# A change to a kernel

A Trainium2 kernel in raw Bass. Each change is traced through the code before it is run; then its result is given, and at the end why.

## The inputs

From the reference program:

~~~python
D_MODEL = 1024
BATCH = 1
SEQ = 256
DEPTH = 1
GRID_W = 64
CTX_LEN = 256
N_MIXERS = 2
MIXER_GDN = 0
MIXER_POOL = 1
N_DIRS = 2
GDN_HEADS = 8
GDN_HEAD_DIM = 128
GDN_KEY_DIM = GDN_HEADS * GDN_HEAD_DIM
GDN_VALUE_DIM = GDN_HEADS * GDN_HEAD_DIM
GDN_QKV_DIM = 2 * GDN_KEY_DIM + GDN_VALUE_DIM
GDN_AB_DIM = N_DIRS * 2 * GDN_HEADS
GDN_PROJ_DIM = GDN_QKV_DIM + GDN_VALUE_DIM + GDN_AB_DIM
CONV_W = 5
CHUNK = 64
POOL_WINDOWS = (2, 4, 8, 16)
POOL_GROUPS = len(POOL_WINDOWS)
POOL_GROUP_DIM = D_MODEL // POOL_GROUPS
N_EXPERTS = 16
EC_CAPACITY_FACTOR = 2
D_EXPERT = 2048
N_MOD = 6
RMS_EPS = 1e-6
DEPTH_2 = 2
Q_BLOCK = 128
D_RNN = 1024
N_RNN_BLOCKS = 8
RNN_BLOCK = D_RNN // N_RNN_BLOCKS
CONV_WIDTH = 4
LRU_C = 8.0
N_HEADS = 16
HEAD_DIM = 64
D_ATTN = N_HEADS * HEAD_DIM
D_FF = 2816
EPS = 1e-6
N_BRANCH = 2
OFF_LRU_X = 0
OFF_LRU_G = OFF_LRU_X + D_RNN
OFF_Q = OFF_LRU_G + D_RNN
OFF_K = OFF_Q + D_ATTN
OFF_V = OFF_K + D_ATTN
OFF_F = OFF_V + D_ATTN
def setup_inputs(seed=0):
    out = dict(first_inputs(seed))
    for name, value in second_inputs(seed + 1).items():
        if name != "x":
            out[name + "_2"] = value
    return out
def setup_inputs(seed=0):
    import zlib
    import numpy as np
    out = dict(_drawn_inputs(seed))
    spreads = {}
    factors = {'ctx': 4.091,
     'c_ctx': 8.0,
     'b_mod': 2.801,
     'norm_mix_g': 8.0,
     'norm_ffn_g': 8.0,
     'gdn_o_gain': 8.0,
     'g_ffn1_2': 4.462,
     'g_mix_2': 4.825,
     'b_gate_2': 8.0,
     'conv_b_2': 2.822,
     'b_a_2': 26.841,
     'b_x_2': 8.0,
     'g_q_2': 8.0,
     'g_k_2': 8.0,
     'g_ffn2_2': 5.088}
    for name, (base, spread) in spreads.items():
        noise = np.random.default_rng([zlib.crc32(name.encode()), seed]).standard_normal(out[name].shape)
        drawn = base * np.exp(spread * noise) if base else spread * noise
        out[name] = __import__('jax').numpy.asarray(drawn.astype(out[name].dtype))
    for name, factor in factors.items():
        out[name] = (out[name] * factor).astype(out[name].dtype)
    return out
~~~

## The kernel

This version passes the check below. Parts that the changes do not touch are left out, as marked.

~~~python
import math
from contextlib import ExitStack
import concourse.bass as bass
from concourse import mybir
ALU = mybir.AluOpType
ACT = mybir.ActivationFunctionType
F32 = mybir.dt.float32
AX_X = mybir.AxisListType.X
P = 128
D = 1024
KC = D // P
T = 256
NT = T // P
# ... lines 14 to 19 left out
NRE = 10
# ... lines 21 to 23 left out
LAYERS = 2
FF = 2816
FC = FF // P
AH = 16
HD = 64
LRU_C = 8.0
C_ID = 0
# ... lines 31 to 45 left out
        self.sem = {n: ctx.enter_context(nc.semaphore(f"{stage}_{n}")) for n in per_turn}
        self.made = {n: 0 for n in per_turn}
    def next(self, name):
        self.made[name] += 1
        return self.sem[name]
    def value(self, turn, name, count):
        return turn * self.per[name] + count
# ... lines 53 to 58 left out
        self.sem = {n: ctx.enter_context(nc.semaphore(f"{stage}_{n}")) for n in per_turn}
        self.made = {n: 0 for n in per_turn}
    def next(self, name):
        self.made[name] += 1
        return self.sem[name]
    def at(self, turn, name, count=None):
# ... lines 65 to 68 left out
def first_block_mixer(nc, env, ctx, tiles):
    a = env.inputs
    def sb(name, shape):
        return tiles.enter_context(nc.sbuf_tensor(name, shape, F32))
# ... lines 73 to 75 left out
    ring = env.ring
    ps = env.ps
# ... lines 78 to 83 left out
    uT = sb("uT", [P, KC, 2 * T])
# ... lines 85 to 90 left out
    gl = sb("gate_log", [P, 4, 32])
# ... lines 92 to 118 left out
    S, W, vs, vn = (space[:, 2048 + 512 * n:2560 + 512 * n].rearrange("p (x c) -> p x c", x=4) for n in range(4))
    Y = space[:, 4096:6144].rearrange("p (u c) -> p u c", u=16)
    X = space[:, 6144:7168].rearrange("p (u c) -> p u c", u=16)
# ... lines 122 to 133 left out
    fs_out = nc.dram_tensor("blocks_out", (4, 2, 64, 1024), F32, kind="Internal").ap()
# ... lines 135 to 165 left out
    env.mix = pr
    env.oT = oT
    env.s_wo = s_wo
    env.s_h1 = s_h1
    env.s_hp = s_hp
    env.mixer_sems = [*rt.sem.values(), *hd.sem.values(), *pr.sem.values(), s_vec, s_x, s_ab, s_mod, *s_w, *s_wo, s_fsw, s_fsr, s_inw, s_xl, s_yl, s_h1, s_hp]
# ... lines 172 to 176 left out
    def blocks_loaded(eng, p, which):
        to, s_in, wide = ((X, s_xl, 2), (Y, s_yl, 4))[which]
        for d in range(2):
            src = fs_out[p, d if which == 0 else 1 - d, 32 * d:32 * d + 32].rearrange("(u b) (i j) -> b i u j", b=4, i=32)
# ... lines 181 to 185 left out
    def sync(sp):
        for n in (2, 3, 0, 1):
            src = a["ctx"] if n < 2 else a["x"]
# ... lines 189 to 192 left out
        at = 0
# ... lines 194 to 272 left out
    def tensor(pe):
# ... lines 274 to 294 left out
        pe.wait_ge(pre.sem["xn"], 4)
# ... lines 296 to 437 left out
        def levels(p):
            hb, par = last_head(p), p % 2
# ... lines 440 to 487 left out
        def scan(p):
            hb, par = last_head(p), p % 2
# ... lines 490 to 588 left out
    def scalar(act):
# ... lines 590 to 596 left out
            act.wait_ge(pre.sem["xsum"], t + 1)
# ... lines 598 to 632 left out
        def head(h, between):
            par, hh = h // 2 % 2, h % 2
# ... lines 635 to 672 left out
        def pair(p):
            hb, par = last_head(p), p % 2
# ... lines 675 to 740 left out
    def vector(dve):
# ... lines 742 to 749 left out
        dve.wait_ge(pre.sem["xsum"], 4)
# ... lines 751 to 758 left out
            nc.vector.tensor_scalar(xrow[:, t, :], xrow[:, t, :], stat[:, 0, t:t + 1], None, ALU.mult).then_inc(pre.next("xn"), 1)
# ... lines 760 to 795 left out
        def unit_cols(h):
            got("length", h)
            par, hh = h // 2 % 2, h % 2
# ... lines 799 to 810 left out
        def v_rows(h):
            par, hh = h // 2 % 2, h % 2
# ... lines 813 to 827 left out
        def blocks(h):
            par, hh = h // 2 % 2, h % 2
# ... lines 830 to 835 left out
        def products_kept(h):
            par, hh = h // 2 % 2, h % 2
# ... lines 838 to 847 left out
        def pair(p):
            hb, par = last_head(p), p % 2
# ... lines 850 to 872 left out
                        nc.vector.tensor_copy(S[:, x, :], ps[4 + x][:, 0:P]).then_inc(pr.next("S"), 1)
                    else:
                        nc.vector.scalar_tensor_tensor(S[:, x, :], S[:, x, :], gtexp[:, 2 * p + hh, d, t:t + 1], ps[4 + x][:, 0:P], ALU.mult, ALU.subtract).then_inc(pr.next("S"), 1)
# ... lines 876 to 1003 left out
EXPERT_SLABS = len(GATE_UP_DOWN)
# ... lines 1005 to 1013 left out
def first_block_moe(nc, env, ctx, tiles):
    a = env.inputs
    def sb(name, shape):
        return tiles.enter_context(nc.sbuf_tensor(name, shape, F32))
    const, ring, ps, hT, modT, vec = env.const, env.ring, env.ps, env.hT, env.modT, env.vec
# ... lines 1019 to 1021 left out
    GC = D // G
# ... lines 1023 to 1043 left out
    hid = beats[:, 0:512]
# ... lines 1045 to 1052 left out
    env.m_h2 = pre.sem["m_h2"]
    env.lvecs = ex.sem["lvecs"]
# ... lines 1055 to 1080 left out
    def sync(sp):
        rows = layer_rows()
        for e in range(EXPERTS):
            for i in range(NR if e == 0 else 0, EXPERT_SLABS):
# ... lines 1085 to 1087 left out
                src = expert_slab(env, e, i)
# ... lines 1089 to 1091 left out
                if 1 <= e <= 3 and rows:
                    to, src = rows.pop(0)
# ... lines 1094 to 1098 left out
    def tensor(pe):
# ... lines 1100 to 1161 left out
        first = pick[:, :, 0:4, :].rearrange("p t e s -> p t (e s)")
# ... lines 1163 to 1171 left out
        def column_groups(i, kk, out, x, cols, first, last):
            for c in range(G):
                ins = nc.tensor.matmul(out[32 * c:32 * c + 32, 0:cols], x, slot_of((q * EXPERT_SLABS + i) % NRE).rearrange("p (k n) -> p k n", k=2 if cols == 512 else 4)[:, kk, c * cols:(c + 1) * cols],
                                       start=first, stop=last, skip_group_check=True)
            return ins
        for q in range(EXPERTS):
            x = xg[:, q // 4 % 2, :, q % 4 * CAP:(q % 4 + 1) * CAP]
            if q % 4 in (1, 2) and q + 4 < EXPERTS:
                half = q % 4 - 1
                pe.wait_ge(ex.sem["pickg"], q // 4 + 1)
                for k in range(4 * half, 4 * half + 4):
                    ins = chosen(ps[2][:, (k % 4) * P:(k % 4 + 1) * P], k, pickg)
                ins.then_inc(ex.next("xg_ps"), 1)
            if q == EXPERTS - 1:
                pe.wait_ge(s_rows, 16 * 28)
                for l in range(LAYERS):
                    ins = nc.tensor.transpose(ps[2][:, l * P:l * P + NVL], env.rows[0:NVL, l, :], const[0:NVL, C_ID, 0:NVL])
                ins.then_inc(ex.next("lvecs_ps"), 1)
            for i, (kind, j) in enumerate(GATE_UP_DOWN):
                n = q * EXPERT_SLABS + i
                pe.wait_ge(env.full[n % NRE], 16 * ((n % NRE < EARLY_MOD) + n // NRE + 1))
                if kind == "d":
                    if j == 0:
                        pe.wait_ge(ex.sem["gsel"], q + 1)
                        for t in range(NT):
                            ins = nc.tensor.transpose(ps[3][:, 256 + t * P:256 + (t + 1) * P], gsel[:, t].rearrange("p g s -> p (g s)"), ident)
# ... lines 1198 to 1203 left out
                        for c in range(4):
                            ins = nc.tensor.transpose(ps[2][:, c * P:(c + 1) * P], hid[:, c:512:4], ident)
                        ins.then_inc(ex.next("hidT_ps"), 1)
                        pe.wait_ge(ex.sem["hidT"], q + 1)
                    for kk in range(4):
                        ins = column_groups(i, kk, ps[3], hidT[:, kk, 32 * j:32 * j + 32], GC, j == 0 and kk == 0, j == 3 and kk == 3)
                else:
                    for kk in range(2):
                        ins = column_groups(i, kk, ps[0 if kind == "g" else 1], x[:, 2 * j + kk, :], 512, j == 0 and kk == 0, j == 3 and kk == 1)
# ... lines 1213 to 1215 left out
            for half in range(2):
                for g in range(G):
                    ins = nc.tensor.matmul(ps[4 + g][:, half * T:(half + 1) * T], ys[32 * g:32 * g + 32, half * P:(half + 1) * P], gpT[32 * g:32 * g + 32, :],
# ... lines 1219 to 1221 left out
        for half in range(2):
# ... lines 1223 to 1336 left out
        env.weighted = weighted
# ... lines 1338 to 1369 left out
V_FFN, V_MIX, V_BG, V_CW, V_CB, V_BA, V_BX, V_LAM, V_GQ, V_GK, V_BF, NVL = (0, 96), 8, 16, 32, 64, 72, 80, 88, 104, 105, 106, 107
def layer_slab(env, layer, i):
    name, how, at, n = LAYER_PLAN[i]
# ... lines 1373 to 1378 left out
def layer_slot(i):
    return (FIRST_SLOT + i) % NR
def layer_prefetch(nc, env, sp):
    for i in range(NR):
        sp.wait_ge(env.slab_free, EARLY_MOD + EXPERTS * EXPERT_SLABS - NRE + i + 1 if i < NR - FIRST_SLOT else SLABS_BEFORE - NR + i + 1)
        env.load(sp, layer_slot(i), layer_slab(env, 0, i))
def second_block(nc, env, out, ctx):
    def sb(name, shape):
        return ctx.enter_context(nc.sbuf_tensor(name, shape, F32))
    const, ring, ps, hT, vec = env.const, env.ring, env.ps, env.hT, env.vec
# ... lines 1389 to 1391 left out
    lam = sb("lru_softplus", [P, 5, KC])
    uT = sb("layer_uT", [P, KC, T])
    hid = sb("ffn_hidden", [P, FC, T])
    gates = hid[:, 0:16, :]
    Sx = hid[:, 16:22, :].rearrange("p a b -> p (a b)").rearrange("p (b h c) -> p b h c", b=2, h=2)
    qn = sb("qnT", [P, KC, T])
    kn = sb("knT", [P, KC, T])
    vtok = sb("v_tokens", [P, NT, D])
    xr = sb("lru_x", [P, KC, T])
    r = sb("lru_r", [P, KC, T])
    ig = sb("lru_i", [P, KC, T])
    la = xr
    gl = sb("lru_gelu", [P, KC, T])
    ug = gl
    sqn = r
    sqb = r[:].rearrange("p (b n) t -> p b (n t)", n=2)
    oT = qn
# ... lines 1409 to 1412 left out
    cumt = sb("cum_tokens", [P, NT, AH])
    mx = sb("attn_stats", [P, 2, 3, NT, 2])
    xrow = r[:].rearrange("p k t -> p (k t)")
    s_out = env.s_out
# ... lines 1417 to 1429 stand in the diff
    def sync(sp):
        base = SLABS_BEFORE - NR + 1
        for l in range(LAYERS):
            for i in range(NR if l == 0 else 0, LAYER_SLABS):
                sp.wait_ge(env.slab_free, l * LAYER_SLABS + base + i)
                env.load(sp, layer_slot(i), layer_slab(env, l, i))
        for half in range(2):
            for t, ready in enumerate(("out_rows", "out_rows_a")):
                sp.wait_ge(pre.sem[ready], half + 1)
                sp.dma_start(out[0, t * P:(t + 1) * P, half * 512:(half + 1) * 512], xrow[:, t * D + half * 512:t * D + (half + 1) * 512]).then_inc(s_out, 16)
        sp.wait_ge(s_out, 16 * 2 * NT)
    def tensor(pe):
        for l in range(LAYERS):
            slab = [0]
            def take():
                i = slab[0]
                pe.wait_ge(env.full[layer_slot(i)], full_at(l, i))
                return ring[:, layer_slot(i), :]
            def used(ins):
                ins.then_inc(env.slab_free, 1)
                slab[0] += 1
            def first_slab(n, name):
                w = take()
                if n == 2:
                    pe.wait_ge(ly.sem["res"], ly.value(l, "res", 6))
# ... lines 1455 to 1474 left out
                used(i)
                pe.wait_ge(ly.sem["xn"], ly.value(l, "xn", 8 * n + 8))
            def columns(x, bank_of, name, before):
                w = take()
                for b in range(2):
                    before(b)
                    bank = ps[bank_of(b)]
                    for j in (2 * b, 2 * b + 1):
                        for k in range(KC):
                            i = nc.tensor.matmul(bank[:, (j % 2) * T:(j % 2 + 1) * T], w[:, k * 512 + j * P:k * 512 + (j + 1) * P], x[:, k, :],
                                                 start=(j % 2 == 0 and k == 0), stop=(k == KC - 1), skip_group_check=True)
                    if b == 0:
# ... lines 1487 to 1508 stand in the diff
                                             start=(k == 0 and m % 2 == 0), stop=(k == FC - 1), skip_group_check=True)
                        if ends and k == FC - 1 and m in (1, 3, 5):
                            i.then_inc(ly.next("down_ps"), 1)
                    k0 += nk
                    used(i)
# ... lines 1514 to 1520 left out
            for s in range(1, 4):
                w = take()
# ... lines 1523 to 1619 left out
                            pe.wait_ge(ly.sem["xr"], ly.value(l, "xr", 4))
# ... lines 1621 to 1636 left out
                    pe.wait_ge(ly.sem["lru"], ly.value(l, "lru", 4))
                pe.wait_ge(ly.sem["gate"], ly.value(l, "gate", 5 + b))
            with_pair(8, gl, "yl_ps", (0, 1), lo_before)
            used(columns(gl, lambda b: 2 + b, "yl_ps", lambda b: pe.wait_ge(ly.sem["gate"], ly.value(l, "gate", 7 + b))))
# ... lines 1641 to 1657 left out
            used(columns(xr, lambda b: 2 + b, "wo_ps", lambda b: None))
            ffn(1)
            assert slab[0] == LAYER_SLABS
        for half in range(2):
            for k in range(4 * half, 4 * half + 4):
                if k % 2 == 0:
                    pe.wait_ge(ly.sem["res"], ly.value(LAYERS - 1, "res", 8 + k // 2 + 1))
                for t in range(NT):
                    i = nc.tensor.transpose(ps[2 * t + half][:, (k % 4) * P:(k % 4 + 1) * P], hT[:, k, t * P:(t + 1) * P], ident)
            i.then_inc(pre.next("outT_ps"), 1)
    S_UP = (0, 11 + 8 + 17 + 6)
    S_DOWN_END = (11 + 8 - 1, LAYER_SLABS - 1)
    S_QK, S_F, S_V, S_LX, S_LG0, S_WA, S_WX, S_LG1, S_G, S_LO, S_AO, S_WO = 19, 23, 24, 26, 28, 29, 30, 31, 32, 36, 38, 40
    def bank_of_run(l, name, b, first_slab, before=0):
        if b % 2 == 0:
            return ly.sem[name], ly.value(l, name, before + b // 2 + 1)
        return env.slab_free, l * LAYER_SLABS + SLABS_BEFORE + first_slab + b // 2 + 1
    def through(l, i):
# ... lines 1676 to 1681 stand in the diff
            vl = vall[:, l, :]
            def first_norm():
                for k in range(KC):
                    act.wait_ge(env.m_h2, k + 1)
# ... lines 1686 to 1688 left out
                    if k in (3, KC - 1):
                        act.wait_ge(ly.sem["nsq"], k // 2 + 1)
                        nc.scalar.activation(rnx[:, 0:2], sqn[:, k, 0:2], ACT.Copy).then_inc(ly.next("nred"), 1)
                        act.wait_ge(ly.sem["nred"], k // 4 + 1)
                act.wait_ge(ly.sem["nsum_ps"], 1)
                nc.scalar.activation(rnb[:, 0:T], ps[7][:, 0:T], ACT.Sqrt, bias=env.eps[:, 1:2], scale=1.0 / D).then_inc(ly.next("nroot"), 1)
                act.wait_ge(pre.sem["first_sum_ps"], 1)
                nc.scalar.activation(rnx[:], ps[6][:, 0:T], ACT.Sqrt, bias=env.eps[:, 0:1], scale=1.0 / D).then_inc(pre.next("first_root"), 1)
            def norm(n):
                for c in range(4):
                    act.wait_ge(ly.sem["res"], ly.value(l, "res", 4 * (n - 1) + c + 1))
                    nc.scalar.activation(sqn[:, 2 * c:2 * c + 2, :], hT[:, 2 * c:2 * c + 2, :], ACT.Square).then_inc(ly.next("nsq"), 1)
# ... lines 1701 to 1720 stand in the diff
                act.wait_ge(ly.sem["qk_sum_ps"], ly.value(l, "qk_sum_ps", b + 1))
                if b >= 1:
                    act.wait_ge(ly.sem["qk_norm"], ly.value(l, "qk_norm", b))
                nc.scalar.activation(rnb[:], ps[4 + b % 2][:, :], ACT.Sqrt, bias=env.eps[:, 0:1], scale=1.0 / HD).then_inc(ly.next("qk_root"), 1)
            for b in range(8):
                if b < 2:
                    act.wait_ge(ly.sem["q_sc"], ly.value(l, "q_sc", b + 1))
                    x = qn[:, 2 * b:2 * b + 2, :].rearrange("p k t -> p (k t)")
                else:
                    act.wait_ge(*bank_of_run(l, "qk_ps", b, S_QK))
# ... lines 1731 to 1738 left out
            for n, (f, s, b) in enumerate(((ACT.Abs, 1.0, 0.0), (ACT.Exp, -1.0, 0.0), (ACT.Ln, 1.0, 1.0))):
                src = fg[0:AH, 0, :] if n == 0 else fg[0:AH, 1, :]
                nc.scalar.activation(fg[0:AH, 1, :], src, f, scale=s, bias=b).then_inc(ly.next("f_act"), 1)
                act.wait_ge(ly.sem["f_act"], ly.value(l, "f_act", n + 1))
            for b in range(4):
                act.wait_ge(*bank_of_run(l, "v_ps", b, S_V))
                nc.scalar.activation(vtok[:, b % 2, (b // 2) * 512:(b // 2 + 1) * 512], ps[b][:, :], ACT.Copy).then_inc(ly.next("v_out"), 1)
# ... lines 1746 to 1751 left out
            def probs_out(p, hh):
                act.wait_ge(ly.sem["pT_ps"], ly.value(l, "pT_ps", 2 * p + hh + 1))
                nc.scalar.activation(pT[hh], ps[6][:, 0:384], ACT.Copy).then_inc(ly.next("pT"), 1)
            def heads_out(p):
                act.wait_ge(ly.sem["o_ps"], ly.value(l, "o_ps", p + 1))
                nc.scalar.activation(oT[:, p, :], ps[7][:, (p % 2) * T:(p % 2 + 1) * T], ACT.Copy).then_inc(ly.next("o_out"), 1)
            def lx_out(b):
                act.wait_ge(*bank_of_run(l, "lx_ps", b, S_LX))
# ... lines 1760 to 1764 left out
            def lg_out(b):
                act.wait_ge(ly.sem["lg_ps"], ly.value(l, "lg_ps", b // 2 + 1)) if b % 2 == 0 else act.wait_ge(env.slab_free, through(l, (S_LG0, S_LG1)[b // 2]))
                nc.scalar.activation(gl[:, 2 * b:2 * b + 2, :], two(ps[b][:, :]), ACT.Gelu_apprx_tanh).then_inc(ly.next("lgelu"), 1)
            def rx_out(which):
                dst, bias, name, dn, s = ((r, V_BA, "ra_ps", "r", S_WA), (ig, V_BX, "ix_ps", "i", S_WX))[which]
                for b in range(4):
                    act.wait_ge(ly.sem[name], ly.value(l, name, b + 1)) if b < 3 else act.wait_ge(env.slab_free, through(l, s))
                    for j in range(2):
                        n = 2 * b + j
                        i = nc.scalar.activation(dst[:, n, :], ps[(2 + b) % 4][:, j * T:(j + 1) * T], ACT.Sigmoid, bias=vl[:, bias + n:bias + n + 1])
                    i.then_inc(ly.next(dn), 1)
            def gate_out(b):
                act.wait_ge(*bank_of_run(l, "g_ps", b, S_G))
# ... lines 1778 to 1780 left out
                i.then_inc(ly.next("gate"), 1)
            def decay_rates():
                act.wait_ge(ly.sem["lam"], ly.value(l, "lam", 1))
                act.wait_ge(ly.sem["r"], ly.value(l, "r", 4))
# ... lines 1785 to 1798 stand in the diff
            exps(1)
            probs_out(0, 0)
            lx_out(2)
            probs_out(0, 1)
# ... lines 1803 to 1837 left out
        for half in range(2):
            act.wait_ge(pre.sem["outT_ps"], half + 1)
            nc.scalar.activation(xrow[:, D + half * 512:D + (half + 1) * 512], ps[2 + half][:, :], ACT.Copy).then_inc(pre.next("out_rows_a"), 1)
    def vector(dve):
        for l in range(LAYERS):
            vl = vall[:, l, :]
            def link(ins):
                ins.then_inc(ly.next("l_self"), 1)
# ... lines 1846 to 1849 left out
            def gained(n, c):
                gain = (None, vl[:, V_MIX:V_MIX + KC], vl[:, V_FFN[1]:V_FFN[1] + KC], vall[:, (l + 1) % LAYERS, V_FFN[0]:V_FFN[0] + KC])[n]
                dve.wait_ge(ly.sem["res"], ly.value(l, "res", 4 * (n - 1) + c + 1))
# ... lines 1853 to 1863 left out
            def norm(n):
                if l or n:
                    for half in range(2):
                        dve.wait_ge(ly.sem["nsq"], ly.value(l, "nsq", 4 * n + 2 * half + 2))
                        i = nc.vector.tensor_tensor(sqn[:, 4 * half:4 * half + 2, :], sqn[:, 4 * half:4 * half + 2, :], sqn[:, 4 * half + 2:4 * half + 4, :], ALU.add)
                    i.then_inc(ly.next("nred"), 1)
                    dve.wait_ge(ly.sem["nred"], ly.value(l, "nred", 2 * n + 1))
                    nc.vector.tensor_tensor(sqn[:, 0:2, :], sqn[:, 0:2, :], sqn[:, 4:6, :], ALU.add).then_inc(ly.next("nred"), 1)
                dve.wait_ge(ly.sem["nroot"], ly.value(l, "nroot", n + 1))
# ... lines 1873 to 1892 stand in the diff
                    ins.then_inc(ly.next("res"), 1)
                    if c >= 1 and (n == 0 or l < LAYERS - 1):
                        gained((1, 3)[n], c - 1)
                if n == 0 or l < LAYERS - 1:
                    gained((1, 3)[n], 3)
            def lam_begin():
                V = vl[:, V_LAM:V_LAM + KC]
                link(nc.vector.tensor_scalar(vl[:, V_GQ:V_GQ + 1], vl[:, V_GQ:V_GQ + 1], HD ** -0.5, None, ALU.mult))
# ... lines 1901 to 1907 stand in the diff
                link(nc.vector.tensor_tensor(lam[:, 2, :], lam[:, 1, :], lam[:, 1, :], ALU.mult))
                link(nc.vector.tensor_scalar(lam[:, 3, :], lam[:, 2, :], 2.0 / 17, 2.0 / 15, ALU.mult, ALU.add))
                for odd in (13, 11, 9, 7, 5, 3, 1):
                    link(nc.vector.tensor_tensor(lam[:, 3, :], lam[:, 3, :], lam[:, 2, :], ALU.mult))
                    link(nc.vector.tensor_scalar(lam[:, 3, :], lam[:, 3, :], 2.0 / odd, None, ALU.add))
                link(nc.vector.tensor_tensor(lam[:, 3, :], lam[:, 3, :], lam[:, 1, :], ALU.mult))
                link(nc.vector.scalar_tensor_tensor(lam[:, 2, :], lam[:, 0, :], 0.0, lam[:, 3, :], ALU.max, ALU.add))
# ... lines 1915 to 1920 stand in the diff
                        first_gained(k - 1)
                first_gained(KC - 1)
            lam_begin()
            norm(0)
            ffn(0)
            norm(1)
            for b in range(2):
                dve.wait_ge(*bank_of_run(l, "qk_ps", b, S_QK))
                nc.vector.tensor_tensor(qn[:, 2 * b:2 * b + 2, :], two(ps[b][:, :]), rn2, ALU.mult).then_inc(ly.next("q_sc"), 1)
            for b in range(8):
                dve.wait_ge(ly.sem["qk_root"], ly.value(l, "qk_root", b + 1))
                link(nc.vector.reciprocal(rnb[:], rnb[:]))
                dst, g = (qn, V_GQ) if b < 4 else (kn, V_GK)
                raw = qn[:, 2 * b:2 * b + 2, :] if b < 2 else two(ps[b % 4][:, :])
                nc.vector.scalar_tensor_tensor(dst[:, 2 * (b % 4):2 * (b % 4) + 2, :], raw, vl[:, g:g + 1], two(rnb[:]), ALU.mult, ALU.mult).then_inc(ly.next("qk_norm"), 1)
            dve.wait_ge(env.slab_free, through(l, S_F))
            nc.vector.tensor_scalar(fg[0:AH, 0, :], ps[6][0:AH, 0:T], vl[0:AH, V_BF:V_BF + 1], None, ALU.add).then_inc(ly.next("f_in"), 1)
# ... lines 1938 to 1943 left out
            def taps(b):
                dve.wait_ge(ly.sem["xr0"], ly.value(l, "xr0", b + 1))
                for j in range(3):
# ... lines 1947 to 1952 left out
                    else:
                        i.then_inc(ly.next("xr"), 1)
            def masked(p):
# ... lines 1956 to 1959 left out
                for hh in range(2):
                    h = 2 * p + hh
                    nc.vector.scalar_tensor_tensor(sx[:, hh, 0:P], ps[4 + hh][:, 0:P], cumt[:, 0, h:h + 1], const[:, C_CAUSAL + 1, :], ALU.add, ALU.add)
                    i = nc.vector.scalar_tensor_tensor(sx[:, hh, P:384], ps[4 + hh][:, P:384], cumt[:, 1, h:h + 1], const[:, C_CAUSAL:C_CAUSAL + 2, :].rearrange("p a b -> p (a b)"), ALU.add, ALU.add)
# ... lines 1964 to 1970 left out
                dve.wait_ge(ly.sem["s_exp"], ly.value(l, "s_exp", p + 1))
                link(nc.vector.reciprocal(m[:, 2], m[:, 2]))
                nc.vector.tensor_tensor(sx[:, :, 0:P], sx[:, :, 0:P], m[:, 2, 0, :].unsqueeze(2).to_broadcast((P, 2, P)), ALU.mult)
                nc.vector.tensor_tensor(sx[:, :, P:384], sx[:, :, P:384], m[:, 2, 1, :].unsqueeze(2).to_broadcast((P, 2, 2 * P)), ALU.mult).then_inc(ly.next("p_norm"), 1)
# ... lines 1975 to 1981 stand in the diff
                for n in (2 * c, 2 * c + 1):
                    i = nc.vector.tensor_tensor_scan(r[:, n, :], la[:, n, :], ig[:, n, :], 0.0, ALU.mult, ALU.add)
                link(i)
                nc.vector.tensor_tensor(gl[:, sl, :], gl[:, sl, :], r[:, sl, :], ALU.mult).then_inc(ly.next("lru"), 1)
# ... lines 1986 to 1998 left out
            for c in range(4):
                dve.wait_ge(ly.sem["i"], ly.value(l, "i", c + 1))
                if c == 3:
                    dve.wait_ge(env.slab_free, through(l, S_WX))
                nc.vector.tensor_tensor(ig[:, 2 * c:2 * c + 2, :], ig[:, 2 * c:2 * c + 2, :], xr[:, 2 * c:2 * c + 2, :], ALU.mult).then_inc(ly.next("ix"), 1)
# ... lines 2004 to 2008 left out
            lru(0)
            masked(6)
            normed(6)
            lru(1)
            lru(2)
            masked(7)
            normed(7)
            lru(3)
            for b in range(4):
                dve.wait_ge(*bank_of_run(l, "yl_ps", b, S_LO))
                nc.vector.tensor_tensor(gates[:, 2 * b:2 * b + 2, :], gates[:, 2 * b:2 * b + 2, :], two(ps[b][:, :]), ALU.mult).then_inc(ly.next("ml"), 1)
            for b in range(4):
# ... lines 2021 to 2026 stand in the diff
                if b >= 1:
                    gained(2, b - 1)
            gained(2, 3)
            norm(2)
            ffn(1)
        for half in range(2):
            dve.wait_ge(pre.sem["outT_ps"], half + 1)
            nc.vector.tensor_copy(xrow[:, half * 512:(half + 1) * 512], ps[half][:, :]).then_inc(pre.next("out_rows"), 1)
    def close():
        ly.close(LAYERS)
# ... lines 2037 to 2039 left out
def build(nc, inputs, out):
    env = Env()
    env.inputs = inputs
    with ExitStack() as ctx:
        env.ctx = ctx
        def sb(name, shape):
            return ctx.enter_context(nc.sbuf_tensor(name, shape, F32))
        env.const = sb("const_masks", [P, N_SHARED, P])
        env.ring = sb("slab_ring", [P, NR, SLAB])
        env.hT = sb("hT", [P, KC, T])
        env.modT = sb("modT", [P, 2, 48])
        env.vec = sb("vec_cols", [P, 216])
        env.eps = sb("eps_col", [P, 2])
        env.router = sb("router_then_probs", [P, 384])
        env.wr = env.router[:, 0:KC * EXPERTS].rearrange("p (k e) -> p k e", k=KC)
        env.wrp = env.router[:, KC * EXPERTS:].rearrange("p (k e) -> p k e", k=KC)
        env.mcoef = sb("moe_coef", [P, KC])
        env.cvec = sb("shift_logits", [P, EXPERTS])
        env.rows = sb("layer_vec_rows", [P, LAYERS, P])
        env.vall = sb("layer_vecs_all", [P, LAYERS, NVL])
        env.gain0 = sb("first_gains", [P, 2, KC])
        env.ps = [ctx.enter_context(nc.psum_tensor(f"bank{i}", [P, 512], F32)) for i in range(8)]
        env.full = [ctx.enter_context(nc.semaphore(f"slot_full{i}")) for i in range(NRE)]
        env.s_out = ctx.enter_context(nc.semaphore("out_stored"))
        env.slab_free = env.ctx.enter_context(nc.semaphore("slab_free"))
# ... lines 2065 to 2067 left out
        env.load = load
        env.moe_prefetch = lambda sp, first, end: moe_prefetch(nc, env, sp, first, end)
        env.layer_prefetch = lambda sp: layer_prefetch(nc, env, sp)
# ... lines 2071 to 2132 left out
def kernel(**inputs):
# ... lines 2134 to 2143 left out
    aps["const"] = nc.dram_tensor("in_masks", arrays["in_masks"].shape, _mybir.dt.float32, kind="ExternalInput").ap()
# ... lines 2145 to 2148 left out
~~~

## The check

Each version is built for the chip and then run in the instruction-level simulator with its race detector on. The run must end, and the outputs must be finite and agree with the reference within bounds. A version can fail by a data race, a semaphore race, a deadlock, NaN or inf, wrong values, a read of memory that it has not written, or a refusal by the build. The simulator fills memory that was never written with NaN and refuses most reads of bytes that still belong to an earlier tile. The race detector takes semaphore waits and drains, with what follows from them, as order. Queue order serves between TensorE's matmuls and transposes, except in the row-tile case below; on another engine it does not order a compute instruction's write after an earlier compute instruction's read, whatever the distance. It also counts as data races, when nothing orders them, two engines on one PSUM bank and 32-partition quadrant, reads included; two matmuls from different row tiles of one tiling mode into one bank and quadrant; and two Pool instructions in which different Q7 cores both read or both write the same 16 partitions, the cores being counted from each operand's start partition. A wait on an engine's compute instruction covers its earlier compute instructions. Most reads of SBUF or PSUM bytes last written under another tensor's name are refused, padding included.

## Change 1, to the kernel above

~~~diff
--- before.py
+++ after.py
@@ -1417,13 +1417,38 @@
     pre = Signals(nc, ctx, "out", {"first_sum_ps": 0, "first_root": 0, "first_self": 0, "first_x": 0, "outT_ps": 0, "out_rows": 0, "out_rows_a": 0})
     ly = Signals(nc, ctx, "layer", {
         "l_self": 76, "lam_x": 1, "ug": 24, "gate_sc": 4, "down_ps": 6, "q_sc": 2, "nsq": 12, "nsum_ps": 3, "nred": 6, "nroot": 3, "xn": 24,
-        "up_ps": 22, "gate_act": 22, "hid": 22, "res": 12,
+        "up_ps": 122, "gate_act": 40, "hid": 44, "sums": 88, "up_copy": 60, "joined": 60, "res": 12,
         "qk_ps": 4, "qk_sq": 8, "qk_sum_ps": 8, "qk_root": 8, "qk_norm": 8, "v_ps": 2, "v_out": 4,
         "f_in": 1, "f_act": 3, "cum": 1, "cumT_ps": 1, "cumt": 1,
         "lx_ps": 2, "xr0": 4, "xr": 4, "ra_ps": 3, "r": 4, "ix_ps": 3, "i": 4, "lg_ps": 2, "lgelu": 4, "g_ps": 4, "gate": 8,
-        "lam_y": 1, "lam": 1, "ix": 4, "lexp": 1, "ltanh": 1, "lsqrt": 1, "lru": 4,
+        "lam": 1, "ix": 4, "lru_act": 4, "lru": 4,
         "s_ps": 8, "s_masked": 8, "s_max": 8, "s_exp": 8, "p_norm": 8, "pT_ps": 16, "pT": 16, "o_ps": 8, "o_out": 8,
         "yl_ps": 2, "ml": 4, "ya_ps": 2, "m": 4, "wo_ps": 2})
+    wsum = [[buf[:, 4 * half:4 * half + 4, :] for buf in pair for half in range(2)] for pair in
+            ((qn, kn), (vtok[:].rearrange("p t (k n) -> p (t k) n", n=T), ig))]
+    xsum = [xr[:].rearrange("p k (h t) -> p (k h) t", h=2)[:, 4 * i:4 * i + 4, :] for i in range(4)]
+    kept = [[gl[:, 4 * par + i, :].rearrange("p (j t) -> p j t", j=2) for i in range(3)] for par in range(2)]
+    UP = 2 * FF // 512
+    E_P1, E_P2, E_P6, E_P5, E_P7, E_P3 = range(1, 7)
+    J_11, J_22, J_12 = range(1, 4)
+    C_P1, C_U2, C_P5 = range(1, 4)
+    def quarter(s, i, t):
+        c = 4 * s + 2 * i
+        return c < FC, hid[:, c % FC:c % FC + 2, t * P:(t + 1) * P]
+    def up_at(n, s, event):
+        return 61 * n + 1 + 6 * (s - 1) + event
+    def joined_at(n, s, event):
+        return 30 * n + 3 * (s - 1) + event
+    def copied_at(n, s, event):
+        return 30 * n + 3 * (s - 1) + event
+    def wsum_at(n, s, event):
+        return 44 * n + (event if s == 1 else 8 + 4 * (s - 2) + event)
+    def xsum_at(n, event):
+        return 44 * n + 4 + event
+    def gate_at(n, s):
+        return 20 * n + min(2 + 4 * s, 20)
+    def hid_at(n, s):
+        return 22 * n + (2 if s == 5 else 2 + 4 * (s - 5))
     def full_at(layer, i):
         s = layer_slot(i)
         return layer * (16 * LAYER_SLABS // NR) + 16 * (len(range(s, EXPERTS * EXPERT_SLABS, NRE)) + (s < EARLY_MOD) + i // NR + 1)
@@ -1487,22 +1512,46 @@
                         i.then_inc(ly.next(name), 1)
                 return i
             def ffn(n):
-                banks = 2 * FC // 2
                 first_slab((0, 2)[n], "up_ps")
-                for s in range(1, banks // 2):
-                    def before(b, s=s):
-                        at = 2 * s + b - 4
-                        if at >= 0:
-                            if at < FC // 2:
-                                pe.wait_ge(ly.sem["gate_act"], ly.value(l, "gate_act", 11 * n + at + 1))
-                            else:
-                                pe.wait_ge(ly.sem["hid"], ly.value(l, "hid", 11 * n + at - 11 + 1))
-                    used(columns(uT, lambda b, s=s: (2 * s + b) % 4, "up_ps", before))
+                for s in range(1, UP):
+                    w = take().rearrange("p (k n) -> p k n", k=KC)
+                    S1, S2, S3, S4 = wsum[s % 2]
+                    T1, T2, T3, T4 = xsum
+                    X, Y, Z = ps[2 * (s % 2)][:, 0:T], ps[2 * (s % 2)][:, T:], ps[2 * (s % 2) + 1][:, 0:T]
+                    def product(out, a, x, start=False):
+                        for j in range(2):
+                            for k in range(4):
+                                i = nc.tensor.matmul(out[:, j * P:(j + 1) * P], a[:, k, j * P:(j + 1) * P], x[:, k, :],
+                                                     start=(start and j == 0 and k == 0), stop=(k == 3), skip_group_check=True)
+                        return i
+                    if s == 2:
+                        pe.wait_ge(ly.sem["gate_sc"], ly.value(l, "gate_sc", 2 * n + 2))
+                    elif s > 2:
+                        pe.wait_ge(ly.sem["joined"], ly.value(l, "joined", joined_at(n, s - 2, J_12)))
+                        if quarter(s - 2, 1, 0)[0]:
+                            pe.wait_ge(ly.sem["gate_act"], ly.value(l, "gate_act", gate_at(n, s - 2)))
+                        else:
+                            pe.wait_ge(ly.sem["hid"], ly.value(l, "hid", hid_at(n, s - 2)))
+                    product(X, w[:, 0:4, 0:256], uT[:, 0:4, 0:P], start=True).then_inc(ly.next("up_ps"), 1)
+                    product(Z, w[:, 4:8, 0:256], uT[:, 4:8, 0:P], start=True).then_inc(ly.next("up_ps"), 1)
+                    if s == 1:
+                        pe.wait_ge(ly.sem["sums"], ly.value(l, "sums", xsum_at(n, 2)))
+                    pe.wait_ge(ly.sem["sums"], ly.value(l, "sums", wsum_at(n, s, 2)))
+                    pe.wait_ge(ly.sem["up_copy"], ly.value(l, "up_copy", copied_at(n, s, C_P1)))
+                    product(X, S2, T2).then_inc(ly.next("up_ps"), 1)
+                    product(Y, S1, T1).then_inc(ly.next("up_ps"), 1)
+                    pe.wait_ge(ly.sem["sums"], ly.value(l, "sums", xsum_at(n, 4) if s == 1 else wsum_at(n, s, 4)))
+                    pe.wait_ge(ly.sem["up_copy"], ly.value(l, "up_copy", copied_at(n, s, C_U2)))
+                    product(X, S3, T3).then_inc(ly.next("up_ps"), 1)
+                    pe.wait_ge(ly.sem["up_copy"], ly.value(l, "up_copy", copied_at(n, s, C_P5)))
+                    product(Y, S4, uT[:, 4:8, P:]).then_inc(ly.next("up_ps"), 1)
+                    pe.wait_ge(ly.sem["joined"], ly.value(l, "joined", joined_at(n, s, J_22)))
+                    used(product(X, w[:, 4:8, 256:512], T4))
                 k0 = 0
                 while k0 < FC:
                     nk = LAYER_PLAN[slab[0]][3]
                     w = take()
-                    pe.wait_ge(ly.sem["hid"], ly.value(l, "hid", 11 * n + (k0 + nk - 1) // 2 + 1))
+                    pe.wait_ge(ly.sem["hid"], ly.value(l, "hid", hid_at(n, 5 + ((k0 + nk - 1) // 2 + 1) // 2)))
                     ends = k0 + nk == FC
                     for k, m in ([(k, m) for m in range(KC) for k in range(k0, FC)] if ends else [(k, m) for k in range(k0, k0 + nk) for m in range(KC)]):
                         i = nc.tensor.matmul(ps[4 + m // 2][:, (m % 2) * T:(m % 2 + 1) * T], w[:, (k - k0) * D + m * P:(k - k0) * D + (m + 1) * P], hid[:, k, :],
@@ -1676,6 +1725,8 @@
         return l * LAYER_SLABS + SLABS_BEFORE + i + 1
     def two(ap):
         return ap.rearrange("p (k t) -> p k t", k=2)
+    def halves(bank):
+        return two(bank[:, 0:T]), two(bank[:, T:])
     def scalar(act):
         act.wait_ge(env.lvecs, 1)
         for l in range(LAYERS):
@@ -1701,20 +1752,36 @@
                 act.wait_ge(ly.sem["nsum_ps"], ly.value(l, "nsum_ps", n + 1))
                 nc.scalar.activation(rnb[:, 0:T], ps[(3, 3, 7)[n]][:, 0:T], ACT.Sqrt, bias=env.eps[:, 0:1], scale=1.0 / D).then_inc(ly.next("nroot"), 1)
             def ffn(n):
-                for b in range(FC // 2):
-                    if b < 2:
-                        act.wait_ge(ly.sem["gate_sc"], ly.value(l, "gate_sc", 2 * n + b + 1))
-                        gate = hid[:, 2 * b:2 * b + 2, :]
-                    else:
-                        act.wait_ge(*bank_of_run(l, "up_ps", b, S_UP[n], 11 * n))
-                        gate = two(ps[b % 4][:, :])
-                    nc.scalar.activation(hid[:, 2 * b:2 * b + 2, :], gate, ACT.Silu).then_inc(ly.next("gate_act"), 1)
+                for b in range(2):
+                    act.wait_ge(ly.sem["gate_sc"], ly.value(l, "gate_sc", 2 * n + b + 1))
+                    nc.scalar.activation(hid[:, 2 * b:2 * b + 2, :], hid[:, 2 * b:2 * b + 2, :], ACT.Silu).then_inc(ly.next("gate_act"), 1)
+                for s in range(1, UP):
+                    X, Y = halves(ps[2 * (s % 2)])
+                    def copied(event, dst, src):
+                        act.wait_ge(ly.sem["up_ps"], ly.value(l, "up_ps", up_at(n, s, event)))
+                        nc.scalar.activation(dst, src, ACT.Copy).then_inc(ly.next("up_copy"), 1)
+                    def gate_joined(i, t, event):
+                        gate, dst = quarter(s, i, t)
+                        if gate:
+                            act.wait_ge(ly.sem["joined"], ly.value(l, "joined", joined_at(n, s, event)))
+                            nc.scalar.activation(dst, dst, ACT.Silu).then_inc(ly.next("gate_act"), 1)
+                    p1, u2, p5 = kept[s % 2]
+                    copied(E_P1, p1, X)
+                    copied(E_P6, u2, X)
+                    gate_joined(0, 0, J_11)
+                    copied(E_P5, p5, Y)
+                    gate_joined(1, 1, J_22)
+                    gate_joined(0, 1, J_12)
+                    gate, dst = quarter(s, 1, 0)
+                    if gate:
+                        act.wait_ge(env.slab_free, through(l, S_UP[n] + s))
+                        nc.scalar.activation(dst, X, ACT.Silu).then_inc(ly.next("gate_act"), 1)
             if l == 0:
                 first_norm()
             else:
                 norm(0)
             act.wait_ge(ly.sem["lam_x"], ly.value(l, "lam_x", 1))
-            nc.scalar.activation(lam[:, 2, :], lam[:, 1, :], ACT.Exp).then_inc(ly.next("lam_y"), 1)
+            nc.scalar.activation(lam[:, 2, :], lam[:, 1, :], ACT.Exp).then_inc(ly.next("lru_act"), 1)
             ffn(0)
             norm(1)
             def qk_root(b):
@@ -1785,14 +1852,14 @@
                 act.wait_ge(ly.sem["ix"], ly.value(l, "ix", 4))
                 for n in range(KC):
                     i = nc.scalar.activation(la[:, n, :], r[:, n, :], ACT.Exp, scale=lam[:, 3, n:n + 1])
-                i.then_inc(ly.next("lexp"), 1)
+                i.then_inc(ly.next("lru_act"), 1)
             def decay_tanh():
                 for n in range(KC):
                     i = nc.scalar.activation(r[:, n, :], r[:, n, :], ACT.Tanh, scale=lam[:, 4, n:n + 1])
-                i.then_inc(ly.next("ltanh"), 1)
+                i.then_inc(ly.next("lru_act"), 1)
             def decay_root():
-                act.wait_ge(ly.sem["ltanh"], ly.value(l, "ltanh", 1))
-                nc.scalar.activation(r[:], r[:], ACT.Sqrt).then_inc(ly.next("lsqrt"), 1)
+                act.wait_ge(ly.sem["lru_act"], ly.value(l, "lru_act", 3))
+                nc.scalar.activation(r[:], r[:], ACT.Sqrt).then_inc(ly.next("lru_act"), 1)
             exps(0)
             lx_out(0)
             lx_out(1)
@@ -1873,20 +1940,71 @@
                 link(nc.vector.reciprocal(rnb[:, 0:T], rnb[:, 0:T]))
                 for k in range(KC):
                     nc.vector.tensor_tensor(uT[:, k, :], ug[:, k, :], rnb[:, 0:T], ALU.mult).then_inc(ly.next("xn"), 1)
+                if n != 1:
+                    xsums(n // 2)
+            def summed(ins):
+                ins.then_inc(ly.next("sums"), 1)
+            def xsums(n):
+                dve.wait_ge(ly.sem["xn"], ly.value(l, "xn", 16 * n + 8))
+                B11, B12, B21, B22 = (uT[:, 4 * i:4 * i + 4, t * P:(t + 1) * P] for i in range(2) for t in range(2))
+                T1, T2, T3, T4 = xsum
+                summed(nc.vector.tensor_tensor(T1, B12, B11, ALU.subtract))
+                dve.wait_ge(ly.sem["sums"], ly.value(l, "sums", xsum_at(n, 1)))
+                summed(nc.vector.tensor_tensor(T2, B22, T1, ALU.subtract))
+                summed(nc.vector.tensor_tensor(T3, B22, B12, ALU.subtract))
+                dve.wait_ge(ly.sem["sums"], ly.value(l, "sums", xsum_at(n, 2)))
+                summed(nc.vector.tensor_tensor(T4, B21, T2, ALU.subtract))
+            def wsums(ll, n, s, first):
+                i = S_UP[n] + s
+                w = ring[:, layer_slot(i), :].rearrange("p (k n) -> p k n", k=KC)
+                A11, A21, A12, A22 = (w[:, 4 * h:4 * h + 4, f * 256:(f + 1) * 256] for h in range(2) for f in range(2))
+                S1, S2, S3, S4 = wsum[s % 2]
+                if first:
+                    dve.wait_ge(env.full[layer_slot(i)], full_at(ll, i))
+                    if s > 2:
+                        dve.wait_ge(env.slab_free, through(ll, i - 2))
+                    summed(nc.vector.tensor_tensor(S1, A21, A22, ALU.add))
+                    dve.wait_ge(ly.sem["sums"], ly.value(ll, "sums", wsum_at(n, s, 1)))
+                    summed(nc.vector.tensor_tensor(S2, S1, A11, ALU.subtract))
+                else:
+                    summed(nc.vector.tensor_tensor(S3, A11, A21, ALU.subtract))
+                    dve.wait_ge(ly.sem["sums"], ly.value(ll, "sums", wsum_at(n, s, 2)))
+                    summed(nc.vector.tensor_tensor(S4, A12, S2, ALU.subtract))
             def ffn(n):
                 for b in range(2):
-                    dve.wait_ge(*bank_of_run(l, "up_ps", b, S_UP[n], 11 * n))
+                    dve.wait_ge(*bank_of_run(l, "up_ps", b, S_UP[n], 61 * n))
                     nc.vector.tensor_tensor(hid[:, 2 * b:2 * b + 2, :], two(ps[b][:, :]), rn2, ALU.mult).then_inc(ly.next("gate_sc"), 1)
-                if n == 0:
-                    lam_end()
-                    if l == 0:
+                for s in range(1, UP):
+                    X, Y = halves(ps[2 * (s % 2)])
+                    Z = two(ps[2 * (s % 2) + 1][:, 0:T])
+                    p1, u2, p5 = kept[s % 2]
+                    def joined(i, t, event, produced, copied, src, own):
+                        gate, dst = quarter(s, i, t)
+                        dve.wait_ge(ly.sem["up_ps"], ly.value(l, "up_ps", up_at(n, s, produced)))
+                        dve.wait_ge(ly.sem["up_copy"], ly.value(l, "up_copy", copied_at(n, s, copied)))
+                        nc.vector.tensor_tensor(dst if gate else own, src, own, ALU.add).then_inc(ly.next("joined"), 1)
+                        if not gate:
+                            dve.wait_ge(ly.sem["gate_act"], ly.value(l, "gate_act", 20 * n + (1 if s == 5 else 20)))
+                            dve.wait_ge(ly.sem["joined"], ly.value(l, "joined", joined_at(n, s, event)))
+                            nc.vector.tensor_tensor(dst, own, dst, ALU.mult).then_inc(ly.next("hid"), 1)
+                    if s + 1 < UP:
+                        wsums(l, n, s + 1, True)
+                    joined(0, 0, J_11, E_P2, C_P1, Z, p1)
+                    if s + 1 < UP:
+                        wsums(l, n, s + 1, False)
+                    joined(1, 1, J_22, E_P7, C_P5, X, p5)
+                    joined(0, 1, J_12, E_P3, C_U2, Y, u2)
+                    gate, dst = quarter(s, 1, 0)
+                    if not gate:
+                        dve.wait_ge(env.slab_free, through(l, S_UP[n] + s))
+                        nc.vector.tensor_tensor(dst, X, dst, ALU.mult).then_inc(ly.next("hid"), 1)
+                    if n == 0 and s == 1:
+                        lam_end()
+                    if n == 0 and l == 0 and s == 2:
                         first_x()
-                for b in range(FC // 2, FC):
-                    dve.wait_ge(*bank_of_run(l, "up_ps", b, S_UP[n], 11 * n))
-                    if b == FC // 2:
-                        dve.wait_ge(ly.sem["gate_act"], ly.value(l, "gate_act", 11 * n + 11))
-                    c = 2 * (b - 11)
-                    nc.vector.tensor_tensor(hid[:, c:c + 2, :], two(ps[b % 4][:, :]), hid[:, c:c + 2, :], ALU.mult).then_inc(ly.next("hid"), 1)
+                if n == 1 and l < LAYERS - 1:
+                    wsums(l + 1, 0, 1, True)
+                    wsums(l + 1, 0, 1, False)
                 for c in range(4):
                     dve.wait_ge(ly.sem["down_ps"], ly.value(l, "down_ps", 3 * n + c + 1)) if c < 3 else dve.wait_ge(env.slab_free, through(l, S_DOWN_END[n]))
                     ins = nc.vector.scalar_tensor_tensor(hT[:, 2 * c:2 * c + 2, :], two(ps[4 + c][:, :]), 0.5, hT[:, 2 * c:2 * c + 2, :], ALU.mult, ALU.add)
@@ -1901,7 +2019,7 @@
                 link(nc.vector.tensor_scalar(lam[:, 0, :], V, -1.0, None, ALU.mult))
                 nc.vector.tensor_tensor(lam[:, 1, :], V, lam[:, 0, :], ALU.min).then_inc(ly.next("lam_x"), 1)
             def lam_end():
-                dve.wait_ge(ly.sem["lam_y"], ly.value(l, "lam_y", 1))
+                dve.wait_ge(ly.sem["lru_act"], ly.value(l, "lru_act", 1))
                 link(nc.vector.tensor_scalar(lam[:, 1, :], lam[:, 2, :], 2.0, None, ALU.add))
                 link(nc.vector.reciprocal(lam[:, 1, :], lam[:, 1, :]))
                 link(nc.vector.tensor_tensor(lam[:, 1, :], lam[:, 1, :], lam[:, 2, :], ALU.mult))
@@ -1915,6 +2033,8 @@
                 nc.vector.tensor_scalar(lam[:, 3, :], lam[:, 2, :], -LRU_C, None, ALU.mult)
                 nc.vector.tensor_scalar(lam[:, 4, :], lam[:, 2, :], LRU_C / 2, None, ALU.mult).then_inc(ly.next("lam"), 1)
             if l == 0:
+                wsums(0, 0, 1, True)
+                wsums(0, 0, 1, False)
                 for k in range(KC):
                     env.weighted(k)
                     if k >= 1:
@@ -1975,7 +2095,7 @@
             def lru(c):
                 if c == 0:
                     dve.wait_ge(ly.sem["lgelu"], ly.value(l, "lgelu", 4))
-                    dve.wait_ge(ly.sem["lsqrt"], ly.value(l, "lsqrt", 1))
+                    dve.wait_ge(ly.sem["lru_act"], ly.value(l, "lru_act", 4))
                 sl = slice(2 * c, 2 * c + 2)
                 link(nc.vector.scalar_tensor_tensor(r[:, sl, :], la[:, sl, :], 1.0, r[:, sl, :], ALU.add, ALU.mult))
                 link(nc.vector.tensor_tensor(ig[:, sl, :], ig[:, sl, :], r[:, sl, :], ALU.mult))
@@ -2021,6 +2141,8 @@
                 dve.wait_ge(*bank_of_run(l, "ya_ps", b, S_AO))
                 link(nc.vector.tensor_tensor(gates[:, 8 + 2 * b:10 + 2 * b, :], gates[:, 8 + 2 * b:10 + 2 * b, :], two(ps[4 + b][:, :]), ALU.mult))
                 nc.vector.tensor_tensor(xr[:, 2 * b:2 * b + 2, :], gates[:, 2 * b:2 * b + 2, :], gates[:, 8 + 2 * b:10 + 2 * b, :], ALU.add).then_inc(ly.next("m"), 1)
+            wsums(l, 1, 1, True)
+            wsums(l, 1, 1, False)
             for b in range(4):
                 dve.wait_ge(*bank_of_run(l, "wo_ps", b, S_WO))
                 nc.vector.tensor_tensor(hT[:, 2 * b:2 * b + 2, :], two(ps[b][:, :]), hT[:, 2 * b:2 * b + 2, :], ALU.add).then_inc(ly.next("res"), 1)
~~~

### Trace

1. The diff in order.
- Signals: "up_ps" 122, "gate_act" 40, "hid" 44; new "sums" 88, "up_copy" 60, "joined" 60; "lam_y", "lexp", "ltanh" and "lsqrt" merge into "lru_act" 4. Helpers add `wsum` (qn, kn, vtok, ig), `xsum` (xr), `kept` (gl), and count functions.
- PE `ffn`: seven products per slab in banks `ps[2*(s%2)]` (X, Y) and `ps[2*(s%2)+1]` (Z); the down loop gets a new "hid" wait.
- ACT: `halves`; `ffn` copies P1, U2, P5 to `kept` and applies Silu; four lru_act increments.
- DVE: `xsums`, `wsums`, `joined`; `lam_end` and `first_x` move into the slab loop; `lru` waits lru_act 4; `wsums` calls stand before layer 0, before wo, and at the end of ffn(1).

2. Are the totals consistent? UP = 5632 / 512 = 11, so s runs 1..10. up_ps: 1 from `first_slab` + 6 × 10 = 61, twice 122. up_copy and joined: 3 × 10 = 30, twice 60. gate_act: 2, then s=1..4 four each (16), then s=5 with c=20 for i=0 only, two: 20. hid: s=5 with c=22 gives 2, s=6..10 give 20: 22. sums: 4 + 4 + 9 × 4 = 44. All match.

3. Is the algebra right? `A11, A21, A12, A22` come from (h,f) = (0,0), (0,1), (1,0), (1,1); h picks the contraction half and f the feature half. S1=A21+A22, S2=S1-A11, S3=A11-A21, S4=A12-S2; T1=B12-B11, T2=B22-T1, T3=B22-B12, T4=B21-T2. X goes P1, then P1+P6, then +P7, then +A22·T4, which is C21. Y is P5+P3, and with u2 it gives C12. X after P7 plus p5 gives C22. Z plus p1 gives C11. The signs agree with the Winograd form.

4. Does Y accumulate onto stale sums, having no start? The first matmul of X at j=0, k=0 has start. The Trainium skill's PSUM page says the clear covers the whole 2 KiB bank in the written quadrants. Y at columns 256:512 therefore finds clear bits at k=0 and overwrites, then adds. X's j=1 columns do the same. Numerically sound.

5. Are the sum operands ready and unshared? For s=1, `wsums` gives sums 1..4 and `xsums` 5..8; PE waits `xsum_at(n, 2)` = 6 and later 8. For s=2, wsum_at gives 9..12, and PE waits 10 and 12. For s=5 it is 21..24. For s=10 it is 41..44. A rewrite of `wsum[s % 2]` at s>2 waits `through(ll, i - 2)`, the end of slab s-2. At s=2 the buffers are qn and kn, not the vtok and ig that slab 1 uses. Each operand has its writer ahead of it.

6. Can `kept` be overwritten early? For s=3, ACT writes p1 after up_ps 1 + 12 + 1 = 14; PE produced that only after joined(s=1, J_12) = 3, which covers DVE's reads of p1, p5 and u2 for s=1. For s=10 the same holds through s=8. gl is also ug, and its last read in the norm precedes "xn" 8, which PE waited for before slab 1. Closed.

7. Do the waits form a cycle in one slab? For s=1: P1 and P2, ACT copy 1, P6 and P5, ACT copies 2 and 3, P7, P3, DVE joined 2, last product. DVE's J_11 needs up 3 and copy 1, and precedes the second `wsums` half, which needs only sums. PE's wait for sums 8 is met by `xsums`; at s=2 its wait for sums 12 needs DVE's J_11 and J_22 work, all fed by events PE has already issued. No cycle appears in the printed lines.

8. Are the PSUM banks kept apart between engines? For s=1, `ps[2]` holds X in columns 0:256 and Y in 256:512, all 128 partitions. A bank tensor is `[P, 512]` fp32, exactly 2 KiB. X and Y are therefore one bank in every quadrant. The Trainium skill's PSUM page says that a TensorE write and a ScalarE or VectorE access to one bank and quadrant collide even at disjoint columns.

9. P1's copy first. ACT waits up_ps 2 (one plus event 1) and reads X in bank 2. PE writes Z in bank 3, then waits `copied_at(n, s, C_P1)` before P6. Separated.

10. The U2 copy next. PE issues `product(X, S2, T2)`, whose last matmul makes up_ps 4, and then directly `product(Y, S1, T1)`, with no wait between them. ACT does `copied(E_P6, u2, X)`: E_P6 = 3, so up_at(0,1,3) = 4. That wait is met when P6 ends. The eight matmuls of P5 write columns 256:512 of bank 2 while ACT reads columns 0:256 of bank 2. Could another wait order them? P5's end is up_ps 5, which ACT waits for only in the next copy. PE's wait for C_U2 stands after P5. Nothing orders the read against P5's writes in either direction.

11. The later pairs in the same slab. `copied(E_P5, p5, Y)` waits up_ps 5; of ACT's copies PE waits only C_U2 before writing P7 into X, so P7 and the p5 read overlap in bank 2. J_22 has DVE read X after event P7 while PE writes P3 into Y, having waited only for C_P5. J_12 has DVE read Y after P3 while PE, past J_22, writes the last product into X. The same holds at s=2 in bank 0, at s=5, and at s=10 in bank 0.

12. DVE and ACT on one bank: at s=1 the later gate Silu for (1, 1) works on hid in SBUF. The last ACT Silu reads X in bank 2 after slab_free, while DVE's J_12 read of Y waits up_ps 7, and ACT's preceding `gate_joined(0, 1, J_12)` waits for that read. For gate slabs this pair is ordered.

13. The merged "lru_act": exp lambda 1, Exp 2, Tanh 3, Sqrt 4, all on ACT. `lam_end` waits 1, `decay_root` 3 and `lru` 4. Each wait matches the event it replaced. Down loop: at k0+nk=22 the wait is hid_at(n, 5 + 11 // 2) = hid_at(n, 10) = 22, all products. No fault.

14. Weighing: counts, algebra and buffer reuse hold. The unordered accesses of steps 10 and 11 occur in every slab from s=1 of the first ffn, whatever the timing, since no semaphore relates the U2 read to P5's writes. The race detector counts this as a PSUM bank conflict. The forecast is a data race on bank 2, between ScalarE's copy of X and TensorE's P5 into Y.

Verdict before the run: it fails with a data race (chance of passing: 4 in 100).

### Result

The version failed with a data race.

~~~text
PsumBankConflict: PSUM bank conflict (core 0): Activation READ(bank2) and the earlier PE WRITE(bank2) both use PSUM bank 2, partitions 0-31, and nothing orders them: the earlier instruction is PE instruction #4212 and engine Activation is only synchronized with PE instructions through #4204.
Prior Instruction I-6051 :  PE Matmult out=[dt.float32@bank2_set+384:[[512, 128], [1, 128]]] in=[dt.float32@lru_x_set+384:[[2048, 128], [1, 128]], dt.float32@v_tokens_set+896:[[2048, 128], [1, 128]]] start_tensor_calc=False stop_tensor_calc=True tile_size=(128, 128) tile_position=(0, 0)  update:S[layer_up_ps]++1
Current Instruction I-12134 : ACT Activation wait:S[layer_up_ps]>=4 out=[dt.float32@lru_gelu_set+1280:[[2048, 128], [1, 256]]] in=[dt.float32@bank2_set:[[512, 128], [1, 256]], 0, 1, 0] func=ActivationFunctionType.Copy  update:S[layer_up_copy]++1
~~~

## Trying a fix

Step 10 found it: the read waiting `layer_up_ps`>=4 is `copied(E_P6, u2, X)`; the prior write at bank2+384 ends P5, eight matmuls after #4204, hence #4212. Step 11's three pairs share the slip: each product needs the preceding reader's wait, which also keeps the bank layout.

~~~diff
--- before.py
+++ after.py
@@ -1540,11 +1540,12 @@
                     pe.wait_ge(ly.sem["up_copy"], ly.value(l, "up_copy", copied_at(n, s, C_P1)))
                     product(X, S2, T2).then_inc(ly.next("up_ps"), 1)
+                    pe.wait_ge(ly.sem["up_copy"], ly.value(l, "up_copy", copied_at(n, s, C_U2)))
                     product(Y, S1, T1).then_inc(ly.next("up_ps"), 1)
                     pe.wait_ge(ly.sem["sums"], ly.value(l, "sums", xsum_at(n, 4) if s == 1 else wsum_at(n, s, 4)))
-                    pe.wait_ge(ly.sem["up_copy"], ly.value(l, "up_copy", copied_at(n, s, C_U2)))
+                    pe.wait_ge(ly.sem["up_copy"], ly.value(l, "up_copy", copied_at(n, s, C_P5)))
                     product(X, S3, T3).then_inc(ly.next("up_ps"), 1)
-                    pe.wait_ge(ly.sem["up_copy"], ly.value(l, "up_copy", copied_at(n, s, C_P5)))
+                    pe.wait_ge(ly.sem["joined"], ly.value(l, "joined", joined_at(n, s, J_22)))
                     product(Y, S4, uT[:, 4:8, P:]).then_inc(ly.next("up_ps"), 1)
-                    pe.wait_ge(ly.sem["joined"], ly.value(l, "joined", joined_at(n, s, J_22)))
+                    pe.wait_ge(ly.sem["joined"], ly.value(l, "joined", joined_at(n, s, J_12)))
                     used(product(X, w[:, 4:8, 256:512], T4))
                 k0 = 0
~~~

Every read of the X/Y bank now ends before TensorE writes that bank again. No increment moves, so all totals stand. Each new wait rests on a copy or join whose inputs are already issued, so no cycle appears: J_22 needs P7 and C_P5, J_12 needs P3 and C_U2. What remains is a second fault hidden by the first, likely in buffers aliased or used by left-out lines, such as `first_x` or the early `wsums` call. Chance of passing: 77 in 100.

The patched version passed the check.

The run shows that the four waits, three moved one product earlier and one new, suffice together. The check reports no cycle, and the second fault that the try names as remaining did not appear; the patched version was not run on a chip. The patch cures the fault, and it adds no more order than one shared bank needs. It gives up the overlap of each product with the preceding read of the other half. No run tested the four waits one by one.

## Why change 1 failed

The deciding rule, that TensorE and a reader conflict per PSUM bank and quadrant even at disjoint columns, is in the Trainium skill's PSUM page. Before the change, a reader waited until both halves of a bank were written, and `before(b)` held the bank's next writes until that reader was done. That page measures `PSUM_COLLISION` and wrong read data on trn2 where such accesses overlap in time, so the fault is real on a chip.

The trace in hindsight. The verdict before the run was right, and step 10 decided it.

Step 7 is false where it says the wait for sums 12 "needs DVE's J_11 and J_22 work". In the DVE loop at s=1, `wsums(l, n, s + 1, False)` stands after J_11 and before J_22, so sums 11 and 12 need J_11 only. The absence of a cycle stands.

Step 6 is false where it says that "the same holds" for s=10. At s=8 the quarters are not gates, so `nc.vector.tensor_tensor(dst, own, dst, ALU.mult)` reads `u2` after J_12's increment. TensorE's wait for `hid_at(n, s - 2)` covers that read, so `kept` is still safe.

Step 1 misplaces two calls: `wsums(l + 1, 0, 1, True)` and `wsums(l + 1, 0, 1, False)` stand after the slab loop of ffn(1) and before its reads of the down product, not at its end. Nothing in the verdict rests on this.

The failing run settles step 10's pair. Step 11's three further pairs are not named in the message, but the code shows them unordered. The patched version orders all four, and its pass does not show that the check would have reported each of the three.

To carry over. When a change packs two accumulators into the same quadrants of one PSUM bank and hands them to readers on other engines at separate counts, check that TensorE issues no write to either accumulator between the increment that a reader awaits and a wait that covers that read.
